# A change to a kernel

A Trainium2 kernel in raw Bass. Each change is traced through the code before it is run; then its result is given, and at the end why.

## The inputs

From the reference program:

~~~python
D_MODEL = 1024
BATCH = 1
SEQ = 256
DEPTH = 4
CHUNK = 64
QBLOCK = 128
ROPE_THETA = 10000.0
EPS = 1e-6
N_MIXERS = 3
N_A = (DEPTH + 2) // 3
N_B = (DEPTH + 1) // 3
N_C = DEPTH // 3
A_WIDTH = D_MODEL
CONV_WIDTH = 3
B_HEADS = 16
B_HEAD_DIM = 64
B_WIDTH = B_HEADS * B_HEAD_DIM
IDX_HEADS = 8
IDX_DIM = 64
IDX_ROPE_DIM = 32
TOPK_MAX = 256
B_IN_COLS = 4 * B_WIDTH + IDX_HEADS * IDX_DIM + IDX_DIM + IDX_HEADS
C_HEADS = 16
C_Q_LORA = 384
C_KV_LORA = 256
C_NOPE = 64
C_ROPE = 32
C_V = 64
C_QK = C_NOPE + C_ROPE
C_WIDTH = C_HEADS * C_V
C_IN_COLS = C_Q_LORA + C_KV_LORA + C_ROPE + C_WIDTH
DEPTH_2 = 2
N_MIXERS_2 = 2
EXPAND = 2
D_INNER = EXPAND * D_MODEL
POOL_WINDOWS = (2, 4, 8, 16)
N_POOL_GROUPS = len(POOL_WINDOWS)
POOL_GROUP_DIM = D_INNER // N_POOL_GROUPS
SB_HEADS = 16
SB_QK_DIM = 64
SB_V_DIM = D_INNER // SB_HEADS
SB_QK_WIDTH = SB_HEADS * SB_QK_DIM
Q_BLOCK = 128
RMS_EPS = 1e-6
N_POOL_LAYERS = (DEPTH_2 + 1) // 2
N_SB_LAYERS = DEPTH_2 // 2
def setup_inputs(seed=0):
    out = dict(first_inputs(seed))
    for name, value in second_inputs(seed + 1).items():
        if name != "x":
            out[name + "_2"] = value
    return out
def setup_inputs(seed=0):
    import zlib
    import numpy as np
    out = dict(_drawn_inputs(seed))
    spreads = {}
    factors = {'b_norm': 2.781,
     'b_q_norm': 8.0,
     'b_k_norm': 8.0,
     'c_norm': 8.0,
     'c_q_lat_norm': 8.0,
     'c_kv_lat_norm': 8.0,
     'c_q_norm': 8.0,
     'c_k_norm': 8.0,
     'norm_g_2': 4.042,
     'pool_scale_2': 7.192,
     'norm_f_2': 2.712}
    for name, (base, spread) in spreads.items():
        noise = np.random.default_rng([zlib.crc32(name.encode()), seed]).standard_normal(out[name].shape)
        drawn = base * np.exp(spread * noise) if base else spread * noise
        out[name] = __import__('jax').numpy.asarray(drawn.astype(out[name].dtype))
    for name, factor in factors.items():
        out[name] = (out[name] * factor).astype(out[name].dtype)
    return out
~~~

## The kernel

This version passes the check below. Parts that the changes do not touch are left out, as marked.

~~~python
from contextlib import ExitStack
import numpy as np
import concourse.bass as bass
from concourse import mybir
F32 = mybir.dt.float32
F32R = mybir.dt.float32r
I32 = mybir.dt.int32
ACT = mybir.ActivationFunctionType
ALU = mybir.AluOpType
ds = bass.ds
P = 128
D = 1024
T = 256
NK = D // P
NT = T // P
SLOT = 4096
EPS = 1e-6
# ... lines 18 to 26 left out
A0, B0, C0, A1, P0, S0, END = 0, 10, 22, 32, 42, 58, 74
# ... lines 28 to 48 left out
        self.eng, self.sem, self.n, self.reg, self.per = eng, sem, 0, None, 0
    def value(self):
        return self.n if self.reg is None else self.reg * self.per + self.n
    def link(self, ins):
        self.n += 1
        ins.then_inc(self.sem, 1)
        self.eng.wait_ge(self.sem, self.value())
# ... lines 56 to 59 left out
def build(nc, a, out):
    ctx = ExitStack()
    with ctx:
        base = [16512]
        def at(name, shape, dt, offset):
            return nc.alloc_sbuf_tensor_at(name, shape, dt, offset=offset)
# ... lines 66 to 70 left out
        raw = [put(f"raw{i}", [P, SLOT]) for i in range(2)]
        whi = [put(f"whi{i}", [P, SLOT], F32R) for i in range(2)]
        wlo = [put(f"wlo{i}", [P, SLOT], F32R) for i in range(2)]
        xT = put("xT", [P, NK, T])
        xh_at = base[0]
        xh, xl = put("xh", [P, NK, T], F32R), put("xl", [P, NK, T], F32R)
        yh_at = base[0]
# ... lines 78 to 90 left out
        raw_third = at("raw_third", [P, SLOT], F32, arena_at + 32 * tile_bytes)
        upad = at("upad", [P, T + 2], F32, arena_at + 18 * tile_bytes)
        xrow = at("xrow", [P, NT, D], F32, arena_at)
# ... lines 94 to 104 left out
        gain_b = at("gain_b", [P, 4, 64], F32, arena_at + 9 * tile_bytes)
        gain_c = at("gain_c", [P, 4, 32], F32, arena_at + 8 * tile_bytes)
        lat = at("lat", [P, NT, 640], F32, arena_at + 8 * tile_bytes)
        lat_scrap = at("lat_scrap", [P, 2, 4, W384], F32, arena_at + 13 * tile_bytes)
        kfull = [at(f"kfull{i}", [P, 8, 96], F32, arena_at + 3 * i * tile_bytes) for i in range(4)]
        qk_tab = at("qk_tab", [P, 2, 2, NT, 64], F32, arena_at + 28 * tile_bytes)
        idx_tab = at("idx_tab", [P, 2, NT, 32], F32, arena_at + 30 * tile_bytes)
        pos_i = at("pos_i", [P, NT], I32, arena_at + 30 * tile_bytes)
# ... lines 113 to 118 stand in the diff
        ident, ones, tri = (cst[:, c:c + P] for c in (C_ID, C_ONE, C_TRI))
        G = put("G", [P, G_COLS])
        c_tab = put("c_tab", [P, 2, 2, NT, 32])
        hf = put("hf", [P, 3, 2, NT * HEADS])
        nf = put("nf", [P, NT * HEADS])
        mask = put("mask", [P, W384])
# ... lines 125 to 127 left out
        rT = put("rT", [P, 8])
# ... lines 129 to 137 left out
        lss, lms, lfac, lscr = put("lss", [P, 8]), put("lms", [P, 4]), put("lfac", [P, 4]), put("lscr", [P, 4])
# ... lines 139 to 142 left out
        acc = ctx.enter_context(nc.psum_tensor("acc", [P, 4, 512], F32))
        aux = ctx.enter_context(nc.psum_tensor("aux", [P, 4, 512], F32))
        sems = {}
        def sem(name):
            if name not in sems:
                sems[name] = ctx.enter_context(nc.semaphore(name))
            return sems[name]
        landed = [sem("landed0"), sem("landed1")]
        hi_ready, lo_ready = sem("hi_ready"), sem("lo_ready")
        unit_done = sem("unit_done")
# ... lines 153 to 195 left out
        TOKEN_UNITS = (B0, B0 + 2, B0 + 3, B0 + 4, B0 + 5)
# ... lines 197 to 233 left out
        def free_slot(eng, u):
            eng.wait_ge(lo_ready, 2 * u - 2)
# ... lines 236 to 245 left out
        def _(sp):
            def load(u, pieces):
                if u >= 2:
                    free_slot(sp, u)
                for dst, src in pieces:
                    sp.dma_start(dst, src).then_inc(landed[u % 2], 16)
# ... lines 252 to 263 left out
            def conv_layer(u0, j):
                src = a["a_w_in"][j].rearrange("(k p) (s c) -> s p k c", p=P, s=4)
                quad = a["a_w_in"][j].rearrange("(k p) (s c) -> p k s c", p=P, s=4)
# ... lines 267 to 276 stand in the diff
                        sp.wait_ge(lo_ready, guard)
                    for s in range(4):
                        sp.dma_start(dst[:, :, s * P:s * P + P], src[s][:, :, ds(f * P, P)])\
# ... lines 280 to 290 stand in the diff
                        step(b, b, 2 * (u0 + b) - 2)
                with sp.Fori(2 if u0 == 0 else 1, 4) as i:
                    for b in range(2):
                        step(b, i * 2 + b, i * 4 + 2 * (u0 + b) - 2)
                for h in range(2):
                    plain(u0 + 8 + h, a["a_w_out"][j], 4 * h, 0)
            def x_half(half):
                c = slice(512 * half, 512 * half + 512)
                for t in range(NT):
                    sp.dma_start(xrow[:, t, c], a["x"][0, t * P:(t + 1) * P, c]).then_inc(sem(f"x_in{half}"), 16)
            x_half(0)
            sp.dma_start(ident, a["constants"][:, C_ID:C_ID + P]).then_inc(sem("ident_in"), 16)
            sp.wait_ge(sem("grow_clear"), 1)
            for dst, part in small_inputs(0, 1):
                sp.dma_start(dst, part).then_inc(sem("a_norm_in"), 16)
            x_half(1)
            sp.dma_start(cst[:, C_IROW:C_COLS], a["constants"][:, C_IROW:C_COLS]).then_inc(sem("inv_in"), 16)
# ... lines 308 to 336 left out
            sp.wait_ge(unit_done, S0 + 12)
            sp.dma_start(gain_f[:, :], a["norm_f_2"].rearrange("(o n) -> o n", o=1).broadcast_to([P, D]))\
                .then_inc(sem("gain_f_in"), 16)
            for t in range(NT):
                sp.wait_ge(sem("row_ready_v"), t + 1)
                sp.dma_start(out[0, t * P:(t + 1) * P, 0:512], yrow[:, t, 0:512]).then_inc(sem("stored"), 16)
            sp.wait_ge(sem("stored"), 32 * NT)
        @block.scalar
        def _(act):
            me = Chain(act, sem("act_chain"))
            A = nc.scalar.activation
            quad = a["a_w_in"][0].rearrange("(k p) (s c) -> p k s c", p=P, s=4)
            for k in range(2):
                act.dma_start(raw[0][:, 512 * k:512 * k + 512].rearrange("p (s c) -> p s c", s=4), quad[:, k, :, 0:P])\
                    .then_inc(sem(f"tile_in{k}"), 16)
            nc.scalar.preload_act_table_set("exp_and_others")
            act.wait_ge(sem("grow_clear"), 1)
            for dst, part in small_inputs(1, 5):
# ... lines 355 to 387 stand in the diff
                A(whi[u][:, c], raw[u][:, c], ACT.Copy).then_inc(sem("first_hi") if q % 2 == 0 else hi_ready, 1)
            def split_half(b, lo, hi, third=False):
                A(whi[b][:, lo:hi], (raw_third if third else raw[b])[:, lo:hi], ACT.Copy).then_inc(hi_ready, 1)
            def split_quarter(u, q):
                if q == 0:
                    act.wait_ge(landed[u % 2], 64 * (u // 2))
                    act.wait_ge(unit_done, u - 1)
                c = half_cut(u)[1] // 4
                ins = A(whi[u % 2][:, c * q:c * q + c], raw[u % 2][:, c * q:c * q + c], ACT.Copy)
                if q % 2:
                    ins.then_inc(hi_ready, 1)
                elif u == C0 + 7 and q == 0:
                    ins.then_inc(sem("quarter_hi"), 1)
            def split(u, part=(0, 1)):
                cut, end = half_cut(u)
                if 0 in part:
                    act.wait_ge(landed[u % 2], 64 * (u // 2))
                    if u >= 2:
                        act.wait_ge(unit_done, u - 1)
# ... lines 407 to 409 left out
            def renorm(m, gain):
                if gain is not None:
                    for n in range(NK):
                        act.wait_ge(sem("x_ready"), 4 * m + n // 2 + 1)
                        A(xh[:, n, :], xT[:, n, :], ACT.Copy, scale=G[:, gain + n:gain + n + 1])\
                            .then_inc(sem("xh_ready"), 1)
                for n in range(2):
                    act.wait_ge(sem("x_ready"), 4 * m + 2 * n + 2)
                    A(arena[:, 4 * n:4 * n + 4, :], xT[:, 4 * n:4 * n + 4, :], ACT.Square)\
                        .then_inc(sem("sq_ready"), 1)
            def root(m, log=False):
                act.wait_ge(sem("ms_ready"), m + 1)
                if log:
                    me.link(A(rT[:, 2:4], rT[:, 0:2], ACT.Ln))
                    A(rT[:, 4:6], rT[:, 2:4], ACT.Exp, scale=-0.5).then_inc(sem("sd_ready"), 1)
                    return
                A(rT[:, 2:4], rT[:, 0:2], ACT.Sqrt).then_inc(sem("sd_ready"), 1)
            def y_high(count, dst, src):
                act.wait_ge(sem("y_ready"), count)
                A(dst, src, ACT.Copy).then_inc(sem("yh_ready"), 1)
            y_count = [0]
            def conv_layer(u0, m):
                cgS, zr, sz, yA = (arena[:, n, :] for n in (10, 12, 14, 17))
                def step(b, i, j, u):
                    act.wait_ge(unit_done, u + 1)
# ... lines 435 to 441 stand in the diff
                    act.wait_ge(sem("y_ready"), y0 + j + 1)
                    A(yh[:, ds(j, 1), :], yA, ACT.Copy).then_inc(sem("yh_ready"), 1)
                y0 = y_count[0]
                ky = 0 if m == 0 else 8
                for b in range(2):
                    step(b, 0, b, u0 + b)
                with act.Fori(1, 4) as i:
                    for b in range(2):
                        step(b, i, i * 2 + b, i * 2 + (u0 + b))
# ... lines 451 to 465 stand in the diff
            def first_half(u):
                act.wait_ge(landed[u % 2], 64 * (u // 2))
                act.wait_ge(unit_done, u - 1)
                for q in range(2):
                    c = slice(1024 * q, 1024 * q + 1024)
                    A(whi[u % 2][:, c], raw[u % 2][:, c], ACT.Copy).then_inc(hi_ready if q else sem("quarter_hi"), 1)
            act.wait_ge(unit_done, B0 + 1)
            for t in range(NT):
                A(raw_slot(t), acc[:, t, :], ACT.Copy).then_inc(sem("tok_raw"), 1)
            first_half(B0 + 2)
            root(1, log=True)
            def token_raw(e):
                act.wait_ge(unit_done, TOKEN_UNITS[e] + 1)
                for j in (2 * e, 2 * e + 1):
                    if j >= 4:
                        act.wait_ge(sem("turned"), j - 3)
                    A(raw_slot(j), acc[:, 2 * (TOKEN_UNITS[e] % 2) + j % 2, :], ACT.Copy, scale=rT[:, 4 + j % 2:5 + j % 2])\
                        .then_inc(sem("tok_raw"), 1)
            def token_squares(e):
                for j in (2 * e, 2 * e + 1):
                    act.wait_ge(sem("tok_raw"), j + 1)
                    if j >= 4:
                        act.wait_ge(sem("square_used"), j - 3)
                    A(square_slot(j), raw_slot(j), ACT.Square).then_inc(sem("tok_square"), 1)
            def token_out(e):
                for j in (2 * e, 2 * e + 1):
                    act.wait_ge(sem("turned"), j + 1)
# ... lines 493 to 500 left out
            act.wait_ge(sem("rt_ready"), 2)
            act.wait_ge(unit_done, B0 + 2)
            A(kif[:, :], acc[0:72, 2, 0:T], ACT.Copy).then_inc(sem("ki_flat"), 1)
# ... lines 504 to 605 left out
            def turn_copy(i):
                act.wait_ge(sem("head_turned"), i + 1)
                dst, gain = turn_out(i)
# ... lines 609 to 700 left out
            for i, (kind, g) in enumerate(POOL_UNITS):
# ... lines 702 to 709 left out
                else:
                    y_count[0] += 1
                    dst = (yh if g < 2 else y2h)[:, 4 * (g % 2):4 * (g % 2) + 4, :]
# ... lines 713 to 764 left out
            def final_rows(t):
                act.wait_ge(sem("rt_ready"), 7 + t)
# ... lines 767 to 771 left out
            def final_root(t):
                act.wait_ge(sem("ms_ready"), 7 + t)
                me.link(A(rT[:, 2 + t:3 + t], rT[:, t:t + 1], ACT.Ln))
                A(rT[:, 4 + t:5 + t], rT[:, 2 + t:3 + t], ACT.Exp, scale=-0.5).then_inc(sem("sd_ready"), 1)
# ... lines 776 to 784 left out
        def _(dve):
            me = Chain(dve, sem("dve_chain"))
            V = nc.vector
            TT, TS, STT = V.tensor_tensor, V.tensor_scalar, V.scalar_tensor_tensor
            def split_half(b, lo, hi, third=False):
                TT(wlo[b][:, lo:hi], (raw_third if third else raw[b])[:, lo:hi], whi[b][:, lo:hi].bitcast(F32),
                   ALU.subtract).then_inc(lo_ready, 1)
# ... lines 792 to 798 stand in the diff
                    .then_inc(sem("first_lo") if q % 2 == 0 else lo_ready, 1)
            def split_quarter(u, q):
                if u == C0 + 7 and q == 0:
                    dve.wait_ge(sem("quarter_hi"), 2)
                elif q % 2 == 0 or (u == C0 + 7 and q == 1):
                    dve.wait_ge(hi_ready, 2 * u + 1 + q // 2)
                c = half_cut(u)[1] // 4
                c = slice(c * q, c * q + c)
                ins = TT(wlo[u % 2][:, c], raw[u % 2][:, c], whi[u % 2][:, c].bitcast(F32), ALU.subtract)
                if q % 2:
                    ins.then_inc(lo_ready, 1)
                elif u == C0 + 7 and q == 0:
                    ins.then_inc(sem("quarter_lo"), 1)
            def split(u, part=(0, 1)):
                cut, end = half_cut(u)
                if 0 in part:
                    dve.wait_ge(hi_ready, 2 * u + 1)
                    split_half(u % 2, 0, cut)
                if 1 in part:
# ... lines 818 to 847 stand in the diff
                        if c < 3:
                            dve.wait_ge(sem("out_bank"), 3 * (m - 1) + c + 1)
                        else:
                            dve.wait_ge(unit_done, (A0, B0, C0, A1, P0, S0, END)[m])
                        dst = xT[:, 2 * c:2 * c + 2, :]
                        src = (acc[:, 2 + c, :] if c < 2 else aux[:, c - 2, :]) if m in (2, 3) else aux[:, c, :]
                        src = src.rearrange("p (n t) -> p n t", n=2)
                        TT(dst, src, dst, ALU.add).then_inc(sem("x_ready"), 1)
                    if c and gain is not None:
                        dve.wait_ge(sem("x_ready"), 4 * m + c)
                        for n in (2 * c - 2, 2 * c - 1):
                            dve.wait_ge(sem("xh_ready"), 8 * m + n + 1)
                            STT(xl[:, n, :], xT[:, n, :], G[:, gain + n:gain + n + 1], xh[:, n, :].bitcast(F32),
                                ALU.mult, ALU.subtract).then_inc(sem("xl_ready"), 1)
            def token_squares(m):
                dve.wait_ge(sem("sq_ready"), 2 * m + 2)
                me.link(TT(arena[:, 0:4, :], arena[:, 0:4, :], arena[:, 4:8, :], ALU.add))
                me.link(TT(arena[:, 0:2, :], arena[:, 0:2, :], arena[:, 2:4, :], ALU.add))
                TT(arena[:, 0, :], arena[:, 0, :], arena[:, 1, :], ALU.add).then_inc(sem("sq_sum"), 1)
            def newton(x, ms, t):
# ... lines 868 to 878 stand in the diff
                    me.link(V.reciprocal(rT[:, 4:6], rT[:, 2:4]))
                newton(rT[:, 4:6], rT[:, 0:2], rT[:, 6:8]).then_inc(sem("rt_ready"), 1)
                if spread:
                    spread_copy(m, square)
            def spread_copy(m, square=False):
                dve.wait_ge(sem("r_psum"), m + 1)
                me.link(V.tensor_copy(r[:, :], aux[:, 1, 0:T]))
                if square:
# ... lines 887 to 889 left out
            rb = r[:, :].rearrange("p (n t) -> p n t", n=1).broadcast_to([P, 2, T])
            def take(u, t, name, scale=None, s=None, space=acc):
                dve.wait_ge(unit_done, u + 1)
                for c in range(2):
                    src, dst = two(space[:, 2 * (u % 2 if s is None else s) + c, :]), arena[:, t + 2 * c:t + 2 * c + 2, :]
                    if scale is None:
                        ins = TT(dst, src, rb, ALU.mult)
                    else:
                        ins = STT(dst, src, scale, rb, ALU.mult, ALU.mult)
                ins.then_inc(sem(name), 1)
            V.memset(pick[:, 0:P], 1.0).then_inc(sem("warm_ready"), 1)
# ... lines 901 to 914 stand in the diff
                def col(n, j):
                    return G[:, ds(j + n, 1)]
                def step(b, j, u):
                    dve.wait_ge(unit_done, u + 1)
                    TT(zr, acc_tile(b, 3), r[:, :], ALU.mult).then_inc(sem("zr_ready"), 1)
                    dve.wait_ge(sem("cg_ready"), j + (8 * k + 1))
                    TT(u0t, cgS, acc_tile(b, 2), ALU.mult).then_inc(sem("u0_ready"), 1)
                    TT(bgr, acc_tile(b, 0), r[:, :], ALU.mult).then_inc(sem("acc_free"), 1)
                    dve.wait_ge(hi_ready, u * 2 + 5)
                    third = isinstance(u, int) and u == A0
                    split_half(b, 0, SLOT // 2, third)
                    dve.wait_ge(sem("u_ready"), j + (8 * k + 1))
                    me.link(TS(c1, upad[:, 2:T + 2], col(w0 + 16, j), col(G_CB + 8 * j2, j), ALU.mult, ALU.add))
                    me.link(STT(c1, upad[:, 1:T + 1], col(w0 + 8, j), c1, ALU.mult, ALU.add))
                    me.link(STT(c1, upad[:, 0:T], col(w0, j), c1, ALU.mult, ALU.add))
                    dve.wait_ge(hi_ready, u * 2 + 6)
                    split_half(b, SLOT // 2, SLOT, third)
                    dve.wait_ge(sem("gate_ready"), j + (8 * k + 1))
                    TT(yA, c1, g, ALU.mult).then_inc(sem("y_ready"), 1)
                for b in range(2):
                    step(b, b, u0 + b)
                with dve.Fori(1, 4) as i:
                    me.enter(i, 1, 6)
                    for b in range(2):
                        step(b, i * 2 + b, i * 2 + (u0 + b))
                me.leave(3)
# ... lines 941 to 944 left out
            def mean_square(m):
                dve.wait_ge(sem("ssq_done"), m + 1)
                TS(rT[:, 0:2], aux[:, 0, 0:2], 1.0 / D, EPS, ALU.mult, ALU.add).then_inc(sem("ms_ready"), 1)
            def first_half(u):
                for q in range(2):
# ... lines 950 to 952 left out
                    else:
                        dve.wait_ge(hi_ready, 2 * u + 1)
                    TT(wlo[u % 2][:, c], raw[u % 2][:, c], whi[u % 2][:, c].bitcast(F32), ALU.subtract)\
                        .then_inc(lo_ready if q else sem("quarter_lo"), 1)
            mean_square(1)
            first_half(B0 + 2)
            dve.wait_ge(sem("ms_ready"), 2)
            dve.wait_ge(sem("sd_ready"), 2)
            newton(rT[:, 4:6], rT[:, 0:2], rT[:, 6:8]).then_inc(sem("rt_ready"), 1)
            dve.wait_ge(sem("tab_ready"), 12)
            def token_turn(e):
                for j in (2 * e, 2 * e + 1):
# ... lines 965 to 968 left out
                    raw = by_head(acc[:, 2 * (TOKEN_UNITS[e] % 2) + t, :] if e else raw_slot(j))
                    turn = by_head(turn_slot(j))
                    sin = idx_tab[:, 1, t, :] if e == 0 else qk_tab[:, 1 - e % 2, 1, t, :]
                    for lo, other in ((0, n), (n, 0)):
                        to, of, by = turn[:, :, lo:lo + n], raw[:, :, other:other + n], over_heads(sin[:, lo:lo + n])
# ... lines 974 to 1006 left out
            V.tensor_copy(kis[:, :, 64:P], kis[:, :, 0:64]).then_inc(sem("ki_done"), 1)
# ... lines 1008 to 1023 left out
            def hide(lo, hi):
                s = score[:, lo:hi]
                me.link(STT(s, mask[:, lo:hi], HIDDEN / NEG, s, ALU.mult, ALU.add))
            def take_largest(lo, hi, rounds):
                s = score[:, lo:hi]
                for _ in range(rounds):
                    me.link(V.max(top8[:, :], s))
                    me.link(V.match_replace(s, top8[:, :], s, TAKEN))
            def chosen(lo, hi):
                TS(pick[:, lo:hi], score[:, lo:hi], (HIDDEN + TAKEN) / 2, NEG, ALU.is_gt, ALU.mult).then_inc(sem("picked"), 1)
            for h in range(8):
                index_head(h)
                if h == 2:
                    split(B0 + 4, (0,))
                if h == 4:
# ... lines 1039 to 1045 stand in the diff
            split(B0 + 5, (0,))
            token_sums(2)
            half_mean(0)
            take_largest(0, P, 2)
# ... lines 1050 to 1072 left out
            halves = [0]
            def half_silu(t):
                halves[0] += 1
                dve.wait_ge(sem("tanh_ready"), halves[0])
# ... lines 1077 to 1133 left out
            def turn_copy(i):
                dve.wait_ge(sem("head_turned"), i + 1)
                dst, gain = turn_out(i)
# ... lines 1137 to 1143 left out
            dve.wait_ge(sem("rt_ready"), 3)
# ... lines 1145 to 1345 left out
            def weighted(t, half):
                dve.wait_ge(sem("final_sq"), 2 * t + half + 1)
                TT(yrow[:, t, HALVES[half]], stick_bank(half, t), gain_f[:, HALVES[half]], ALU.mult)\
                    .then_inc(sem("weighted"), 1)
            for t in range(NT):
# ... lines 1351 to 1355 left out
                STT(ms, lss[:, 2 * t + 1:2 * t + 2], 1.0 / D, part, ALU.mult, ALU.add).then_inc(sem("ms_ready"), 1)
                weighted(t, 1)
                dve.wait_ge(sem("ms_ready"), 7 + t)
                dve.wait_ge(sem("sd_ready"), 7 + t)
                newton(f, ms, scratch).then_inc(sem("rt_ready"), 1)
                dve.wait_ge(sem("rt_ready"), 7 + t)
                dve.wait_ge(sem("weighted"), 2 * t + 1)
                TS(yrow[:, t, 0:512], yrow[:, t, 0:512], f, None, ALU.mult).then_inc(sem("row_ready_v"), 1)
        @block.gpsimd
        def _(pool):
            TT, TS = nc.gpsimd.tensor_tensor, nc.gpsimd.tensor_scalar
            me = Chain(pool, sem("pool_chain"))
            nc.gpsimd.memset(grow[:, :, :], 1.0).then_inc(sem("grow_clear"), 1)
            for t in range(NT):
                pool.dma_start(pos_i[:, t:t + 1], a["positions"].rearrange("o (t p) -> t p o", p=P)[t])\
                    .then_inc(sem("pos_in"), 16)
# ... lines 1372 to 1379 stand in the diff
                pool.wait_ge(sem("yh_ready"), yl_n[0])
                TT(dst, src, high.bitcast(F32), ALU.subtract).then_inc(sem("yl_ready"), 1)
            def conv_layer(k):
                cgS, u0t, zr, bgr, sz, c1, g, yA = (arena[:, n, :] for n in (10, 11, 12, 13, 14, 15, 16, 17))
                if k == 1:
                    pool.wait_ge(sem("x_ready"), 13)
                    pool.dma_start(count[:, :], a["counts"].broadcast_to([P, 4 * T])).then_inc(sem("count_in"), 16)
                me.link(nc.gpsimd.memset(upad[:, 0:2], 0.0))
                pool.wait_ge(sem("r2_ready"), k + 1)
                y0 = yl_n[0]
                with pool.Fori(0, 8) as j:
                    pool.wait_ge(sem("u0_ready"), j + (8 * k + 1))
                    TT(upad[:, 2:T + 2], u0t, r2[:, :], ALU.mult).then_inc(sem("u_ready"), 1)
                    pool.wait_ge(sem("acc_free"), j + (8 * k + 1))
                    pool.wait_ge(sem("sz_ready"), j + (8 * k + 1))
                    TT(g, bgr, sz, ALU.mult).then_inc(sem("gate_ready"), 1)
                    pool.wait_ge(sem("yh_ready"), j + (y0 + 1))
                    TT(yl[:, ds(j, 1), :], yA, yh[:, ds(j, 1), :].bitcast(F32), ALU.subtract)\
                        .then_inc(sem("yl_ready"), 1)
                yl_n[0] += 8
# ... lines 1400 to 1402 left out
            def angles(ang, k_, part_, turned):
                for s, quarter in ((0, 0.25), (1, 0.0)):
# ... lines 1405 to 1413 left out
                    if quarter:
                        me.link(TS(w_, w_, float(np.pi / 2), None, ALU.add))
                    TS(w_, w_, -PI_SAFE, PI_SAFE, ALU.max, ALU.min).then_inc(sem("angle_ready"), 1)
            def token_squares(m):
                pool.wait_ge(sem("sq_ready"), 2 * m + 2)
                me.link(TT(arena[:, 0:4, :], arena[:, 0:4, :], arena[:, 4:8, :], ALU.add))
                me.link(TT(arena[:, 0:2, :], arena[:, 0:2, :], arena[:, 2:4, :], ALU.add))
                TT(arena[:, 0, :], arena[:, 0, :], arena[:, 1, :], ALU.add).then_inc(sem("sq_sum"), 1)
            for t in range(NT):
                me.link(TS(ang[:, 0, t, :], cst[:, C_IROW:C_IROW + 48], pos_f[:, t:t + 1], None, ALU.mult))
            angles(ang[:, 0, :, :], ang[:, 1, :, :], ang[:, 2, :, :],
# ... lines 1425 to 1434 stand in the diff
            cosB, sinB, cosI, sinI = trig[:, 0, :, 0:32], trig[:, 1, :, 0:32], trig[:, 0, :, 32:48], trig[:, 1, :, 32:48]
            for n in range(2):
                for half in range(2):
                    c, other = slice(32 * half, 32 * half + 32), slice(32 - 32 * half, 64 - 32 * half)
                    TT(qk_tab[:, n, 0, :, c], cosB, by_token(gain_b[:, n, c]), ALU.mult).then_inc(sem("tab_ready"), 1)
                    TT(qk_tab[:, n, 1, :, c], sinB, by_token(gain_b[:, n + 2 * (half == 0), other]), ALU.mult)\
                        .then_inc(sem("tab_ready"), 1)
            for half in range(2):
# ... lines 1443 to 1452 stand in the diff
                    c, other = slice(16 * half, 16 * half + 16), slice(16 - 16 * half, 32 - 16 * half)
                    TT(c_tab[:, n, 0, :, c], cosI, by_token(gain_c[:, n, c]), ALU.mult)
                    ins = TT(c_tab[:, n, 1, :, c], sinI, by_token(gain_c[:, n + 2 * (half == 0), other]), ALU.mult)
            me.link(ins)
            def token_rope(j):
                e, t = j // 2, j % 2
                pool.wait_ge(sem("tok_turn"), j + 1)
                raw, turn = by_head(raw_slot(j)), by_head(turn_slot(j))
                if e == 0:
                    raw, turn = raw[:, :, 0:32], turn[:, :, 0:32]
# ... lines 1463 to 1484 left out
            pool.wait_ge(sem("turned"), 10)
# ... lines 1486 to 1514 left out
            pool.wait_ge(sem("sq_ready"), 2 * 4 + 2)
# ... lines 1516 to 1521 left out
            for g in range(4):
                pool.wait_ge(sem("xb_taken"), 2 * g + 2)
                src = 0
                for n in range(ORDER[g] + 1):
                    w, lo = 2 ** n, 2 ** (n + 1) - 1
                    dst = 1 + n % 2
# ... lines 1528 to 1539 left out
            pool.dma_start(mask[:, :], a["stick_mask"]).then_inc(sem("stick_in"), 16)
# ... lines 1541 to 1545 left out
        def _(pe):
# ... lines 1547 to 1552 left out
            def w_view(u, k, c):
                return (whi[u % 2][:, 0:k * c].rearrange("p (k c) -> p k c", k=k),
                        wlo[u % 2][:, 0:k * c].rearrange("p (k c) -> p k c", k=k))
            def unit(u, tiles, h, l, before=None, k0=0, first=True, part=None):
                K, C = unit_shape(u)
# ... lines 1558 to 1568 stand in the diff
                    elif u >= 2 and k == 0:
                        pe.wait_ge(lo_ready, 2 * u + 1)
                    if u >= 2 and k == (K + 1) // 2:
                        pe.wait_ge(lo_ready, 2 * u + 2)
                    if before:
                        before(k)
                    for n, (o, c, m) in enumerate(tiles):
                        ins = three(o, wh[:, k, c:c + m], wl[:, k, c:c + m], h[:, k0 + k, :], l[:, k0 + k, :],
                                    first and k == 0 and n % 2 == 0)
                if ka + kn == K:
                    ins.then_inc(unit_done, 1)
# ... lines 1580 to 1588 left out
            def square_sums(m):
                if m < 6:
                    pe.wait_ge(sem("sq_sum"), m + 1)
                for n in range(1 if m < 6 else NK):
                    if m == 6 and n == 0:
                        pe.wait_ge(sem("x_ready"), 4 * m + 3)
                    if m == 6 and n % 4 == 0:
                        pe.wait_ge(sem("sq_ready"), 2 * m + 1 + n // 4)
                    for t in range(NT):
                        ins = mm(aux[:, 0, t:t + 1], arena[:, n, t * P:t * P + P], ones[:, 0:1],
                                 n == 0 and t == 0)
# ... lines 1600 to 1608 stand in the diff
                pe.wait_ge(sem("rt_ready"), m + 1)
                for t in range(NT):
                    ins = mm(aux[:, 1, t * P:t * P + P], rT[:, 4 + t:5 + t].broadcast_to([P, P]), ident, True)
                ins.then_inc(sem("r_psum"), 1)
            def out_unit(u, k0, h, l, wait, first):
                unit(u, [(aux_tile(n), P * n, P) for n in range(NK)], h, l, wait, k0=k0, first=first)
            def last_out_unit(u, k0, h, l, before):
                wh, wl = w_view(u, 4, 1024)
                pe.wait_ge(lo_ready, 2 * u + 2)
# ... lines 1618 to 1624 left out
                ins.then_inc(unit_done, 1)
# ... lines 1626 to 1628 left out
            pe.wait_ge(sem("warm_ready"), 1)
            busy(16)
            pe.wait_ge(sem("ident_in"), 16)
            for n in range(NK):
                if n == 4:
                    busy(3)
                if n % 4 == 0:
                    pe.wait_ge(sem(f"x_in{n // 4}"), 32)
# ... lines 1637 to 1644 left out
            def transpose_parameters():
                pe.wait_ge(sem("grow_in"), 16 * 4)
                pe.wait_ge(sem("grow_last"), 16 * 6)
                pe.wait_ge(sem("x_ready"), 3)
                nc.tensor.transpose(aux[:, 2, 0:P], grow[:, 0, :], ident)
                nc.tensor.transpose(aux[:, 2, P:P + 18], grow[0:18, 1, :], ident[0:18, 0:18]).then_inc(sem("g_psum"), 1)
# ... lines 1651 to 1653 left out
            def conv_layer(u0, m, k, y0):
                unit(u0, in_tiles(0), xh, xl, x_wait(m))
                unit(u0 + 1, in_tiles(1), xh, xl, spread_late(m))
                whv, wlv = zip(*(w_view(b, 8, 512) for b in range(2)))
                with pe.Fori(1, 4) as i:
                    for b in range(2):
                        pe.wait_ge(sem("acc_free"), i * 2 + (8 * k + b - 1))
                        for kt in range(8):
                            if kt in (0, 4):
                                pe.wait_ge(lo_ready, i * 4 + (2 * (u0 + b) + 1 + kt // 4))
                            for n in range(4):
                                ins = three(acc_tile(b, n), whv[b][:, kt, P * n:P * n + P],
                                            wlv[b][:, kt, P * n:P * n + P], xh[:, kt, :], xl[:, kt, :],
                                            kt == 0 and n % 2 == 0)
                        ins.then_inc(unit_done, 1)
                out_pair(u0 + 8, y0)
# ... lines 1670 to 1694 left out
                    ins.then_inc(sem("turned"), 1)
# ... lines 1696 to 1975 left out
                pe.wait_ge(sem("x_ready"), 24)
# ... lines 1977 to 1997 left out
            for i in range(HEADS + 2):
# ... lines 1999 to 2005 left out
                if 1 <= i <= HEADS:
# ... lines 2007 to 2010 left out
                    o, sp = aux[:, 2 + h % 2, :], work[:, 2 + h % 2, :]
# ... lines 2012 to 2074 left out
~~~

## The check

Each version is built for the chip and then run in the instruction-level simulator with its race detector on. The run must end, and the outputs must be finite and agree with the reference within bounds. A version can fail by a data race, a semaphore race, a deadlock, NaN or inf, wrong values, a read of memory that it has not written, or a refusal by the build. The simulator fills memory that was never written with NaN and refuses most reads of bytes that still belong to an earlier tile. The race detector takes semaphore waits and drains, with what follows from them, as order. Queue order serves between TensorE's matmuls and transposes, except in the row-tile case below; on another engine it does not order a compute instruction's write after an earlier compute instruction's read, whatever the distance. It also counts as data races, when nothing orders them, two engines on one PSUM bank and 32-partition quadrant, reads included; two matmuls from different row tiles of one tiling mode into one bank and quadrant; and two Pool instructions in which different Q7 cores both read or both write the same 16 partitions, the cores being counted from each operand's start partition. A wait on an engine's compute instruction covers its earlier compute instructions. Most reads of SBUF or PSUM bytes last written under another tensor's name are refused, padding included.

## Change 1, to the kernel above

~~~diff
--- before.py
+++ after.py
@@ -113,6 +113,7 @@
         pos_f = at("pos_f", [P, NT], F32, arena_at + 30 * tile_bytes + 64)
         yrow = at("yrow", [P, NT, D], F32, arena_at + 16 * tile_bytes)
         gain_f = at("gain_f", [P, D], F32, xh_at)
+        square_scrap = at("square_scrap", [P, 4, 512], F32, yh_at)
         final_scrap = at("final_scrap", [P, 2, D], F32, arena_at + 40 * tile_bytes)
         count = at("count", [P, 4 * T], F32, arena_at + 43 * tile_bytes)
         cst = put("cst", [P, C_COLS])
@@ -267,10 +268,6 @@
                 def first_tile(u, k):
                     return sp.dma_start(raw[u][:, 512 * k:512 * k + 512].rearrange("p (s c) -> p s c", s=4),
                                         quad[:, k, :, P * u:P * u + P])
-                def whole(dst, f, signal):
-                    to = dst[:, :].rearrange("p (k c) -> p k c", k=8)
-                    for s in range(4):
-                        sp.dma_start(to[:, :, s * P:s * P + P], src[s][:, :, f * P:f * P + P]).then_inc(signal, 16)
                 def step(b, f, guard):
                     dst = slot(b, 8, 512)
                     if guard is not None:
@@ -280,11 +277,13 @@
                             .then_inc(landed[b], 16)
                 if u0 == 0:
                     for k in range(2, 8):
-                        first_tile(0, k).then_inc(sem(f"first_in{k // 2}"), 16)
+                        first_tile(0, k).then_inc(sem(f"first_in{k // 2}" if k > 3 else f"tile_in{k}"), 16)
                     sp.dma_start(cst[:, P:C_IROW], a["constants"][:, P:C_IROW]).then_inc(sem("cst_in"), 16)
                     for k in range(8):
                         first_tile(1, k).then_inc(sem(f"second_in{k // 2}"), 16)
-                    whole(raw_third, 2, landed[0])
+                    for k in range(8):
+                        sp.dma_start(raw_third[:, 512 * k:512 * k + 512].rearrange("p (s c) -> p s c", s=4),
+                                     quad[:, k, :, 2 * P:3 * P]).then_inc(landed[0] if k > 3 else sem("third_in"), 16)
                     step(1, 3, 4)
                 else:
                     for b in range(2):
@@ -355,33 +354,44 @@
                 act.dma_start(dst, part).then_inc(sem("grow_in"), 16)
             def first_x():
                 def high(n):
-                    act.wait_ge(sem("x_ready"), n // 2 + 1)
+                    act.wait_ge(sem("x_ready") if n else sem("warm_ready"), n // 2 + 1 if n else 2)
                     A(xh[:, n, :], xT[:, n, :], ACT.Copy, scale=G[:, G_A + n:G_A + n + 1]).then_inc(sem("xh_ready"), 1)
                 def tile_high(k):
                     c = slice(512 * k, 512 * k + 512)
                     act.wait_ge(sem(f"tile_in{k}"), 16)
-                    A(whi[0][:, c], raw[0][:, c], ACT.Copy).then_inc(sem("first_hi") if k else sem("tile_hi"), 1)
+                    A(whi[0][:, c], raw[0][:, c], ACT.Copy)\
+                        .then_inc(sem("first_hi") if k < 3 else hi_ready, 1)
                 def turned(c):
                     act.wait_ge(sem("x_psum"), c + 1)
                     A(xT[:, 2 * c:2 * c + 2, :], aux[:, c, :].rearrange("p (n t) -> p n t", n=2), ACT.Copy)\
                         .then_inc(sem("x_ready"), 1)
+                def squares(half):
+                    act.wait_ge(sem(f"x_in{half}"), 32)
+                    for t in range(NT):
+                        n = 2 * t + half
+                        A(square_scrap[:, n, :], xrow[:, t, 512 * half:512 * half + 512], ACT.Square,
+                          accum_out=lss[:, n:n + 1]).then_inc(sem("sq_ready" if half == 0 else ("ssq_done", "sq_sum")[t]), 1)
                 tile_high(0)
+                squares(0)
                 high(0)
+                tile_high(1)
+                turned(1)
                 high(1)
-                tile_high(1)
-                first_quarter(0, 1)
-                turned(1)
                 high(2)
+                tile_high(2)
                 high(3)
+                tile_high(3)
                 first_quarter(0, 2)
                 turned(2)
                 high(4)
                 high(5)
+                first_quarter(0, 3)
                 turned(3)
                 high(6)
                 high(7)
-                first_quarter(0, 3)
                 first_quarter(1, 0)
+                squares(1)
+                first_quarter(1, 1)
             def first_quarter(u, q):
                 c = slice(1024 * q, 1024 * q + 1024)
                 act.wait_ge(sem(f"first_in{q}" if u == 0 else f"second_in{q}"), 32)
@@ -435,7 +445,8 @@
                     A(cgS, acc_tile(b, 1), ACT.Copy).then_inc(sem("cg_ready"), 1)
                     act.wait_ge(landed[b], i * 64 + 64 * (u0 // 2 + 1))
                     third = isinstance(u, int) and u == A0
-                    split_half(b, 0, SLOT // 2, third)
+                    if not third:
+                        split_half(b, 0, SLOT // 2)
                     act.wait_ge(sem("zr_ready"), ky + j + 1)
                     A(sz, zr, ACT.Silu).then_inc(sem("sz_ready"), 1)
                     split_half(b, SLOT // 2, SLOT, third)
@@ -451,15 +462,17 @@
                 y_count[0] += 8
                 split(u0 + 10)
             first_x()
-            renorm(0, None)
-            for q in range(1, 4):
+            root(0)
+            for q in range(2, 4):
                 first_quarter(1, q)
-            root(0)
+            act.wait_ge(unit_done, 1)
+            act.wait_ge(sem("third_in"), 64)
+            split_half(0, 0, SLOT // 2, True)
+            conv_layer(A0, 0)
             act.wait_ge(sem("angle_ready"), 2)
             for s in range(2):
                 A(trig[:, s, :, :], work[:, 2 + s, 0:96].rearrange("p (t c) -> p t c", t=NT), ACT.Sin)\
                     .then_inc(sem("trig_ready"), 1)
-            conv_layer(A0, 0)
             nc.scalar.preload_act_table_set("natural_log_exp_and_others")
             renorm(1, G_B)
             split(B0 + 1)
@@ -792,7 +805,7 @@
             def first_quarter(u, q):
                 c = slice(1024 * q, 1024 * q + 1024)
                 if q % 2 == 0:
-                    dve.wait_ge(sem("first_hi"), 2 * u + q // 2 + 1)
+                    dve.wait_ge(sem("first_hi"), 2 * u + q // 2 + 3)
                 else:
                     dve.wait_ge(hi_ready, 2 * u + q // 2 + 1)
                 TT(wlo[u][:, c], raw[u][:, c], whi[u][:, c].bitcast(F32), ALU.subtract)\
@@ -818,30 +831,44 @@
                     dve.wait_ge(hi_ready, 2 * u + 2)
                     split_half(u % 2, cut, end)
             def first_x():
+                def turned(n):
+                    V.tensor_copy(xT[:, n, :], aux[:, 0, n * T:n * T + T])\
+                        .then_inc(sem("x_ready") if n else sem("warm_ready"), 1)
                 def tile_low(k):
                     c = slice(512 * k, 512 * k + 512)
-                    dve.wait_ge(sem("first_hi") if k else sem("tile_hi"), 1)
+                    dve.wait_ge(sem("first_hi") if k < 3 else hi_ready, k + 1 if k < 3 else 1)
                     TT(wlo[0][:, c], raw[0][:, c], whi[0][:, c].bitcast(F32), ALU.subtract)\
-                        .then_inc(sem("first_lo") if k else sem("tile_lo"), 1)
+                        .then_inc(sem("first_lo") if k < 3 else lo_ready, 1)
                 def low(n):
-                    dve.wait_ge(sem("x_ready"), n // 2 + 1)
+                    dve.wait_ge(sem("x_ready") if n else sem("warm_ready"), n // 2 + 1 if n else 2)
                     dve.wait_ge(sem("xh_ready"), n + 1)
                     STT(xl[:, n, :], xT[:, n, :], G[:, G_A + n:G_A + n + 1], xh[:, n, :].bitcast(F32),
                         ALU.mult, ALU.subtract).then_inc(sem("xl_ready"), 1)
                 dve.wait_ge(sem("x_psum"), 1)
-                V.tensor_copy(xT[:, 0:2, :], aux[:, 0, :].rearrange("p (n t) -> p n t", n=2)).then_inc(sem("x_ready"), 1)
+                turned(0)
                 tile_low(0)
                 low(0)
+                turned(1)
+                tile_low(1)
                 low(1)
-                tile_low(1)
-                first_quarter(0, 1)
                 low(2)
+                tile_low(2)
                 low(3)
+                tile_low(3)
                 first_quarter(0, 2)
-                for n in range(4, 8):
-                    low(n)
+                low(4)
+                low(5)
                 first_quarter(0, 3)
+                low(6)
+                low(7)
                 first_quarter(1, 0)
+            def first_mean():
+                halves = lss[:, 0:4].rearrange("p (t h) -> p t h", t=NT)
+                dve.wait_ge(sem("sq_ready"), 2)
+                dve.wait_ge(sem("ssq_done"), 1)
+                dve.wait_ge(sem("sq_sum"), 1)
+                me.link(TT(rT[:, 0:2], halves[:, :, 0], halves[:, :, 1], ALU.add))
+                TS(rT[:, 0:2], rT[:, 0:2], 1.0 / D, EPS, ALU.mult, ALU.add).then_inc(sem("ms_ready"), 1)
             def renorm(m, gain):
                 for c in range(5):
                     if c < 4:
@@ -868,11 +895,9 @@
                 me.link(TT(t, x, x, ALU.mult))
                 me.link(STT(t, t, -0.5, ms, ALU.mult, ALU.mult))
                 return STT(x, t, 1.5, x, ALU.add, ALU.mult)
-            def factor(m, square=False, spread=True, log=False, between=None):
+            def factor(m, square=False, spread=True, log=False):
                 dve.wait_ge(sem("ssq_done"), m + 1)
                 TS(rT[:, 0:2], aux[:, 0, 0:2], 1.0 / D, EPS, ALU.mult, ALU.add).then_inc(sem("ms_ready"), 1)
-                if between:
-                    between()
                 dve.wait_ge(sem("ms_ready"), m + 1)
                 dve.wait_ge(sem("sd_ready"), m + 1)
                 if not log:
@@ -901,14 +926,18 @@
             dve.wait_ge(sem("ga_psum"), 1)
             me.link(V.tensor_copy(G[:, 0:16], acc[:, 3, 0:16]))
             first_x()
-            token_squares(0)
+            first_mean()
             first_quarter(1, 1)
-            factor(0, spread=False, between=lambda: first_quarter(1, 2))
-            first_quarter(1, 3)
+            dve.wait_ge(sem("ms_ready"), 1)
+            dve.wait_ge(sem("sd_ready"), 1)
+            me.link(V.reciprocal(rT[:, 4:6], rT[:, 2:4]))
+            newton(rT[:, 4:6], rT[:, 0:2], rT[:, 6:8]).then_inc(sem("rt_ready"), 1)
+            first_quarter(1, 2)
             dve.wait_ge(sem("g_psum"), 1)
             V.tensor_copy(G[:, 16:G_COLS], aux[:, 2, 16:G_COLS]).then_inc(sem("g_ready"), 1)
             dve.wait_ge(sem("g_ready"), 1)
             spread_copy(0, True)
+            first_quarter(1, 3)
             def conv_layer(u0, j2, k):
                 cgS, u0t, zr, bgr, sz, c1, g, yA = (arena[:, n, :] for n in (10, 11, 12, 13, 14, 15, 16, 17))
                 w0 = G_CW + 24 * j2
@@ -1039,7 +1068,7 @@
                     token_sums(1)
                 if h == 5:
                     split(B0 + 4, (1,))
-            dve.wait_ge(sem("mask_in"), 16)
+            dve.wait_ge(sem("gain_in"), 80)
             hide(0, P)
             take_largest(0, P, 3)
             token_turn(2)
@@ -1372,8 +1401,6 @@
             pool.wait_ge(sem("grow_clear"), 1)
             for dst, part in small_inputs(5, 11):
                 pool.dma_start(dst, part).then_inc(sem("grow_last"), 16)
-            for n, name in enumerate(("b_q_norm", "b_k_norm")):
-                pool.dma_start(gain_b[:, n, :], a[name].broadcast_to([P, 64])).then_inc(sem("gain_in"), 16)
             yl_n = [0]
             def y_low(dst, src, high):
                 yl_n[0] += 1
@@ -1425,10 +1452,14 @@
                    lambda s: work[:, 2 + s, 0:96].rearrange("p (t c) -> p t c", t=NT))
             def by_token(ap):
                 return ap.rearrange("p (t c) -> p t c", t=1).broadcast_to([P, NT, ap.shape[1]])
+            for n, name in enumerate(("b_q_norm", "b_k_norm")):
+                pool.dma_start(gain_b[:, n, :], a[name].broadcast_to([P, 64])).then_inc(sem("gain_in"), 16)
             for n, name in enumerate(("c_q_norm", "c_k_norm")):
-                pool.dma_start(gain_c[:, n, :], a[name][:, 64:96].broadcast_to([P, 32])).then_inc(sem("gain_c_in"), 16)
-            pool.dma_start(mask[:, :], a["chunk_mask"]).then_inc(sem("mask_in"), 16)
-            pool.wait_ge(sem("gain_in"), 32)
+                pool.dma_start(gain_c[:, n, :], a[name][:, 64:96].broadcast_to([P, 32])).then_inc(sem("gain_in"), 16)
+            pool.dma_start(mask[:, :], a["chunk_mask"]).then_inc(sem("gain_in"), 16)
+            conv_layer(0)
+            token_squares(1)
+            pool.wait_ge(sem("gain_in"), 80)
             TS(gain_b[:, 2:4, :], gain_b[:, 0:2, :], -1.0, None, ALU.mult).then_inc(sem("gain_neg"), 1)
             pool.wait_ge(sem("gain_neg"), 1)
             pool.wait_ge(sem("trig_ready"), 2)
@@ -1443,10 +1474,7 @@
                 c = slice(16 * half, 16 * half + 16)
                 nc.gpsimd.tensor_copy(idx_tab[:, 0, :, c], cosI).then_inc(sem("tab_ready"), 1)
                 TS(idx_tab[:, 1, :, c], sinI, 1.0 if half else -1.0, None, ALU.mult).then_inc(sem("tab_ready"), 1)
-            conv_layer(0)
-            token_squares(1)
             pool.wait_ge(sem("tab_ready"), 12)
-            pool.wait_ge(sem("gain_c_in"), 32)
             me.link(TS(gain_c[:, 2:4, :], gain_c[:, 0:2, :], -1.0, None, ALU.mult))
             for n in range(2):
                 for half in range(2):
@@ -1558,11 +1586,11 @@
                 wh, wl = w_view(u, K, C)
                 ka, kn = part or (0, K)
                 for k in range(ka, ka + kn):
-                    if u == 0 and k == 0:
-                        pe.wait_ge(sem("tile_lo"), 1)
-                    if u < 2 and k % 4 == (1 if u == 0 and k < 4 else 0):
-                        pe.wait_ge(sem("first_lo"), 2 * u + k // 4 + 1)
-                    if u < 2 and k % 4 == 2:
+                    if u == 0 and k < 3:
+                        pe.wait_ge(sem("first_lo"), k + 1)
+                    elif u < 2 and k % 4 == 0:
+                        pe.wait_ge(sem("first_lo"), 2 * u + k // 4 + 3)
+                    if u < 2 and k % 4 == (3 if u == 0 and k < 4 else 2):
                         pe.wait_ge(lo_ready, 2 * u + k // 4 + 1)
                     if u == C0 + 7 and k in (0, 2):
                         pe.wait_ge(lo_ready if k else sem("quarter_lo"), 2 * u + 1 if k else 2)
@@ -1600,9 +1628,9 @@
                 ins.then_inc(sem("ssq_done"), 1)
             def spread_late(m):
                 def before(k):
-                    if k == 1:
+                    if k == 1 and m:
                         square_sums(m)
-                    if k == (5 if m == 5 else 4):
+                    if k == (5 if m == 5 else 4 if m else 2):
                         spread(m)
                 return before
             def spread(m):
~~~

### Trace

1. Inventory in diff order.
 - square_scrap [P,4,512] F32, aliased at yh_at.
 - SP: `whole` removed. Tiles 2 and 3 of unit 0 now signal tile_in2/tile_in3; raw_third arrives in eight DMAs on third_in and landed[0].
 - ACT first_x: high(0) waits on warm_ready; tile_high runs for k 0..3; squares() is new; turned(1) moves ahead of high(1); first_quarter is reordered.
 - ACT step: the third's first half is split before the loop. renorm(0) is removed, root(0) moves earlier, and the Sin calls move after conv_layer(A0, 0).
 - DVE: first_quarter counts change; first_x has its own turned(0) and turned(1); first_mean is new; `between` is dropped; spread_copy comes before first_quarter(1, 3); the mask wait becomes gain_in 80.
 - Pool: gain and mask DMAs move and share gain_in; conv_layer(0) and token_squares(1) come before the tables.
 - PE: new lo waits; no square_sums(0); spread(0) at k 2.

2. square_scrap is 4*512*4 = 8192 bytes per partition. yh holds NK*T*4 = 8192 bytes if it is shaped like xh. Nothing shown reads the scrap. DVE first_mean waits on all four square signals before rt_ready, and the first yh write waits on y_ready, downstream of that. The alias has an order.

3. squares(half) waits x_in{half} >= 32, and x_half makes two DMAs of 16 each. It writes lss column n = 2t+half. Signals: half 0 gives sq_ready 2; half 1 gives ssq_done 1 and sq_sum 1. Before the change sq_ready got 2 from renorm(0, None), ssq_done 1 from PE and sq_sum 1 from token_squares(0). Later waits such as `2 * m + 2` and `m + 1` keep their bases. The xrow partition is the token, so lss (t h) summed over h is the per-token sum that the aux matmul gave. Square is an ACT function and accum_out targets SBUF. No fault here.

4. first_hi counts: tile_high 0,1,2 give 1,2,3; quarter (0,2) gives 4, (1,0) gives 5, (1,2) gives 6. DVE waits `2 * u + q // 2 + 3`: 4, 5, 6. hi_ready: tile 3 gives 1, (0,3) 2, (1,1) 3, (1,3) 4; the DVE waits are 1, 2, 3, 4. PE unit 0: k 0..2 wait first_lo 1..3, k=3 lo_ready 1, k=4 first_lo 4, k=6 lo_ready 2. Unit 1: k=0 waits 5, k=2 waits lo 3, k=4 waits 6, k=6 waits lo 4. These counts all agree.

5. raw_third: third_in gets 4*16 = 64 and landed[0] gets 64. ACT waits unit_done 1 and third_in 64, then writes whi[0] columns 0..2047 and makes hi_ready 5. In step (0,0) the second half makes 6 after landed[0] >= 64. DVE waits 5 and then 6. unit_done 1 follows PE's use of whi[0], and PE's use follows DVE's low parts. The early write is covered.

6. xT and x_ready. Formerly DVE copied both halves of aux bank 0 in one instruction, making x_ready 1. ACT high(0) waited for 1 before ACT added its own 2, 3 and 4, so each value had one producer.
 Now DVE does `V.tensor_copy(xT[:, n, :], aux[:, 0, n * T:n * T + T])`, with `sem("x_ready") if n else sem("warm_ready")`. turned(0) makes warm_ready 2 after the memset's 1; high(0) waits 2, which needs both. That one holds.
 turned(1) on DVE makes an x_ready increment after tile_low(0) and low(0).

7. ACT order is now tile_high(0), squares(0), high(0), tile_high(1), turned(1), high(1). ACT's turned(1) waits only `sem("x_psum"), c + 1` = 2, copies bank 1 into xT[:, 2:4] and increments x_ready. high(1) then waits `n // 2 + 1 if n else 2`; for n=1 that is x_ready >= 1. Which increment meets it?
 Candidates are DVE's turned(1), which writes xT[:, 1, :], and ACT's own turned(1), which writes tiles 2 and 3. high(1) reads xT[:, 1, :].

8. Does anything place DVE's turned(1) ahead of ACT's? DVE needs first_hi 1 and xh_ready 1, both from ACT; these make DVE wait for ACT, not the reverse. On the ACT side, tile_high(1) waits tile_in1 (a DMA) and turned(1) waits x_psum (PE). PE fills bank 1 with no shown wait on the DVE copy of tile 1; lines 1637 to 1644 are left out, but the first wait in first_x on DVE is for x_psum 1. No printed wait has ACT follow DVE's turned(1).
 If ACT reaches its increment first, x_ready is 1 while xT[:, 1, :] is unwritten, and high(1) proceeds. If DVE is first, the same wait is met by the right increment. Two unordered engines can satisfy one threshold.

9. DVE low(1) also waits x_ready >= 1 and xh_ready >= 2, and may be released by either increment. high(2) waits 2, which needs both: by then ACT has made only one and turned(2) comes later. transpose_parameters waits 3, which needs at least two ACT increments, so bank 2 has been read. Only the threshold of 1 is ambiguous. Its data consequence is the unordered DVE write and ACT read of xT[:, 1, :].

10. Remaining places. rT: link, then ms_ready 1, ACT Sqrt, sd_ready, reciprocal, newton; ordered. PE spread(0) at k=2 of unit 1 waits rt_ready 1. DVE makes it after first_quarter(1, 1), and PE needs first_quarter(1, 2) only at k=4, so there is no cycle. spread_copy needs r_psum from that k=2 and precedes first_quarter(1, 3), which PE needs at k=6; this is fine too.

11. Pool: gain_in reaches 2+2+1 DMAs * 16 = 80, and both waits ask for the full 80. conv_layer(0) uses tiles 10..17 and upad at 18; gain_b is at 9 and gain_c at 8. token_squares(1) writes tiles 0..3. ACT's renorm(1) follows the Sin calls on ACT. The place of work and trig is left out, so their survival through the conv layer stays open.

12. Weighing: the x_ready >= 1 wait in high(1) comes very early and is ambiguous on every schedule, since the two increments have no order. The wait itself precedes the unsafe read, so the forecast is a semaphore race, with a data race on xT[:, 1, :] as the nearest alternative label.

Verdict before the run: it fails with a semaphore race (chance of passing: 6 in 100).

### Result

The version failed with a semaphore race.

~~~text
SemaphoreRace: Activation (I-623) waits for semaphore $133 x_ready >= 1, which can be met by Activation (I-621) (incremented it to 1) and also by DVE (I-1889) (incremented it to 2): on hardware the wait may pass after either.
~~~

## Trying a fix

Steps 7 to 9 found this: I-621 is ACT's `turned(1)`, I-1889 DVE's `turned(1)`, and I-623 the wait in `high(1)`. Putting `high(1)` first places ACT's increment after a wait that only DVE's can meet, which also settles DVE's `low(1)`.

~~~diff
--- before.py
+++ after.py
@@ -376,6 +376,6 @@
                 high(0)
                 tile_high(1)
+                high(1)
                 turned(1)
-                high(1)
                 high(2)
                 tile_high(2)
~~~

ACT cannot raise `x_ready` before its wait for 1 has passed, so DVE supplies 1 and ACT supplies 2, 3 and 4. DVE's `turned(1)` needs only `tile_high(0)` and `high(0)` from ACT, both earlier, so no cycle appears. Later totals stay unchanged. The remaining risk is a fault hidden so far, chiefly the delayed `Sin` reads of `work` and the moved table loads, whose placements are partly left out. Chance of passing: 77 in 100.

The patched version passed the check.

The pass confirms that the `x_ready` fault is gone and that it hid no second failure; the patched version was not run on a chip. The swap cures the fault. It gives up the chance for Activation's bank 1 copy to run ahead of DVE's copy of tile 1, which touches other data. A separate semaphore for that DVE copy would keep the overlap if the later `x_ready` thresholds were adjusted. The forecast's doubt about `work` rested on left-out placements.

## Why change 1 failed

An increment that a wait did not count is safe when it is ordered after the wait, or after the increments that the wait counted. The message shows a pair that has neither order. Before the change, `high(0)` waited for `x_ready` >= 1 ahead of Activation's `turned(1)`, so only the single DVE copy of both tiles could meet it.

A chip can be harmed (not run). The Trainium skill's architecture overview says engines run in parallel and synchronize only through semaphores, so `high(1)` can read `xT[:, 1, :]` before DVE writes it.

The trace in hindsight. Steps 6 to 8 decided the case: two producers, Activation's `turned(1)` ahead of `high(1)`, and a threshold that either increment meets. Step 9 rightly added DVE's `low(1)`, whose wait the same swap settles.

The counts of steps 4 and 11 hold on a recount: the `first_hi` waits of `first_quarter` on DVE are 4, 5 and 6, the `hi_ready` waits are 1 to 4, and `gain_in` reaches 5 * 16 = 80. The total of `x_ready` in `first_x` is 1 + 3 = 4, before and after the patch.

Step 1 says that the gain and mask DMAs on Pool move. Only the two for `gain_b` do; those for `gain_c` and `mask` keep their place and change only their semaphore. Step 2 assumed the shape of `yh`, step 8 rested partly on left-out PE lines, and step 11 left the place of `work` and `trig` open. The patched version keeps those parts and passes, so the check accepts them. The data race that step 12 named as the nearest alternative is the consequence of the same missing order on `xT[:, 1, :]`, not a second fault.

To carry over. When a split or a move lets a second engine's increment of the same semaphore come before one that a wait counts, list every increment that can reach each threshold. Check that the wait cannot pass without the intended producer.
